# A change to a kernel

A Trainium2 kernel in raw Bass. Each change is traced through the code before it is run; then its result is given, and at the end why.

## The inputs

From the reference program:

~~~python
D_MODEL = 2048
BATCH = 1
SEQ = 256
DEPTH = 2
N_EVEN = (DEPTH + 1) // 2
N_ODD = DEPTH // 2
A_HEADS = 8
A_DK = 128
A_DV = 128
A_QK = A_HEADS * A_DK
A_WIDTH = A_HEADS * A_DV
B_HEADS = 8
B_DK = 128
B_DV = 128
B_QK = B_HEADS * B_DK
B_WIDTH = B_HEADS * B_DV
CONV_K = 4
CHUNK = 64
EVEN_IN = 2 * A_QK + 2 * A_WIDTH + 2 * B_QK + 2 * B_WIDTH + 2 * B_HEADS
EVEN_OUT = A_WIDTH + B_WIDTH
C_HEADS = 16
C_GROUPS = 4
C_HPG = C_HEADS // C_GROUPS
C_DK = 128
C_DV = 128
C_Q = C_HEADS * C_DK
C_KV = C_GROUPS * C_DK
CMP_LEN = 32
CMP_STRIDE = 16
SEL_BLOCK = 64
N_SEL = 8
WINDOW = 512
Q_BLOCK = 128
SEL_Q_BLOCK = 64
SEL_FORCE = 1e4
ODD_IN = C_Q + 6 * C_KV + 3 * C_HEADS
ODD_OUT = C_HEADS * C_DV
D_FF = -(-8 * D_MODEL // (3 * 256)) * 256
NORM_EPS = 1e-6
NEG_INF = -1e30
HEAD_DIM = 64
MIX_WIDTH = D_MODEL // 4
BRANCH_W = MIX_WIDTH // 2
N_HEADS = BRANCH_W // HEAD_DIM
N_IN_PARTS = 8
ROPE_THETA = 10000.0
DIL_PAIRS = ((128, 1), (512, 4), (2048, 16))
DIL_STEPS = 128
def setup_inputs(seed=0):
    out = dict(first_inputs(seed))
    for name, value in second_inputs(seed + 1).items():
        if name != "x":
            out[name + "_2"] = value
    return out
def setup_inputs(seed=0):
    import zlib
    import numpy as np
    out = dict(_drawn_inputs(seed))
    spreads = {}
    factors = {'norm_g_2': 8.0, 'diff_lam_2': 8.0, 'diff_subln_g_2': 50.02, 'final_norm_g_2': 8.061}
    for name, (base, spread) in spreads.items():
        noise = np.random.default_rng([zlib.crc32(name.encode()), seed]).standard_normal(out[name].shape)
        drawn = base * np.exp(spread * noise) if base else spread * noise
        out[name] = __import__('jax').numpy.asarray(drawn.astype(out[name].dtype))
    for name, factor in factors.items():
        out[name] = (out[name] * factor).astype(out[name].dtype)
    return out
~~~

## The kernel

This version passes the check below. Parts that the changes do not touch are left out, as marked.

~~~python
from contextlib import ExitStack
import numpy as np
import concourse.bass as bass
from concourse import mybir
F32 = mybir.dt.float32
F32R = mybir.dt.float32r
ALU = mybir.AluOpType
ACTF = mybir.ActivationFunctionType
AX = mybir.AxisListType.X
D = 2048
NKT = 16
DFF = 5632
SLOT = 1024
NRAW = 4
# ... lines 15 to 20 stand in the diff
LAMBDA = 0.8 - 0.6 * float(np.exp(-0.3))
def constants():
    r = np.arange(128)[:, None]
    t = np.arange(128)[None, :]
    levels = [1, 2, 4, 8, 16, 32, 64]
    wc, mk = [], []
    for m in levels:
        same = (r // (2 * m)) == (t // (2 * m))
        mid = (t // (2 * m)) * 2 * m + m
        second = (t >= mid) & (r >= mid) & (r <= t)
        first = (t < mid) & (r > t) & (r < mid)
        wc.append((same & (second | first)).astype(np.float32))
# ... lines 33 to 36 left out
    out = {
        "c_wc": np.concatenate(wc, 1),
        "c_mk": np.concatenate(mk, 1),
# ... lines 40 to 77 left out
class Steps:
# ... lines 79 to 81 left out
    def inc(self, *name):
        self.n += self.by
        self.line.n += 1
        assert self.at.get(name, self.n) == self.n, name
        self.at[name] = self.n
        self.place[self.n] = self.line.n
        return self.sem, self.by
    def also(self, *name):
        self.at[name] = self.n
    def of(self, *name):
        return self, self.at.get(name, 0)
    def last(self):
        return (self, self.n) if self.n else (None, 0)
class Banks:
# ... lines 96 to 99 left out
        self.now, self.turn, self.stamp, self.before = [None] * 8, [0] * 8, 0, {}
# ... lines 101 to 104 left out
        self.before[name], self.now[b], self.where[name] = self.now[b], name, b
# ... lines 106 to 108 left out
    def ap(self, *name):
        return self.aps[self.where[name]]
    def empty(self, steps, *name):
        up = steps.inc(*name)
        self.emptied[name] = steps.last()
        return up
# ... lines 115 to 119 left out
        self.engine, self.seen = engine, {}
    def wait_ge(self, steps, n):
        if steps is None or isinstance(self.engine, Silent):
            return
        assert n > 0
        place = steps.place[n]
        if place > self.seen.get(id(steps.line), 0):
            self.seen[id(steps.line)] = place
            self.engine.wait_ge(steps.sem, n)
# ... lines 129 to 147 left out
class Order:
    def __init__(self):
        self.steps, self.done, self.prepared, self.slot, self.last_slot = [], {}, 0, 0, 0
    def put(self, *step):
        self.steps.append(step)
        self.done[step] = self.slot
# ... lines 154 to 160 left out
    def prep(self, upto):
        while self.prepared <= min(upto, self.last_slot):
            self.put("prep", self.prepared)
            self.prepared += 1
    def next_slot(self):
        s = self.slot
        self.slot += 1
        self.prep(s + LEAD)
        return s
def pause(n):
    for _ in range(n):
        yield
def drain(g):
    for _ in g:
        pass
def write_order(slots):
    o = Order()
    put, need = o.put, o.need
    o.last_slot = len(slots) - 1
    def together(main, *sides):
        sides = list(sides)
        for _ in main:
            for g in sides:
                next(g, None)
        while sides:
# ... lines 186 to 194 stand in the diff
            yield
        put("sq", st, 0, 3)
        put("sq", st, 1, 3)
        put("pre", st)
        yield
    def cols(st, sink):
        if st == 0:
            put("pool", (4, 5, 6, 7))
            ahead, fed = feed(st), 2
        for c, wd in enumerate(WIDTHS[st]):
            if wd < 64:
# ... lines 206 to 212 left out
            elif c or st == 0:
# ... lines 214 to 227 left out
    def cross(st):
# ... lines 229 to 241 left out
        for j in range(n_tail):
            o.prep(min(s[j] + 3, c[0]))
# ... lines 244 to 267 left out
        for j in range(n_tail):
            row(j, 1)
            if j < 2:
                put("new_h", st, 0, 2 * j)
                put("new_h", st, 0, 2 * j + 1)
                o.prep(c[j + 1])
# ... lines 274 to 623 left out
def build(nc, A, out):
    with ExitStack() as ctx:
        def sb(name, n, dt=F32):
            return ctx.enter_context(nc.sbuf_tensor(name, [128, n], dt))
# ... lines 628 to 634 left out
        UTH = sb("UTH", NKT * 256, F32R)[:].rearrange("p (k n) -> p k n", k=NKT)
        UTL = sb("UTL", NKT * 256, F32R)[:].rearrange("p (k n) -> p k n", k=NKT)
        RAW = [sb(f"RAW{i}", SLOT)[:] for i in range(NRAW)]
        WHL = [(sb(f"WH{i}", SLOT, F32R)[:], sb(f"WL{i}", SLOT, F32R)[:]) for i in range(NW)]
# ... lines 639 to 646 left out
        MK = sb("MK", 8 * 128)[:]
        ONE = sb("ONE", 128)[:]
        SM = sb("SM", 512)[:]
        GP = sb("GP", 96)[:].rearrange("p (v k) -> p v k", v=6)
        ST3 = sb("ST3", 144)[:]
        GN = sb("GN", 2)[:]
        CW = sb("CW", 96)[:].rearrange("p (c j) -> p c j", j=4)
        ident = MK[:, 896:1024]
        PRE = WC[:, 1024:1152].bitcast(F32)
        SUF = WC[:, 896:1024].bitcast(F32)
        PS = ctx.enter_context(nc.psum_tensor("PS", [128, 8, 512], F32))
        banks = Banks([PS[:, i, :] for i in range(8)])
# ... lines 659 to 687 left out
        Y, LTM, S, U = KT, QT, w3(5120, 512, 4), KB
# ... lines 689 to 757 left out
        def qk_of(st, chunk, h, j=0):
# ... lines 759 to 788 left out
        home, before, held = [], [], [None] * (NW + NX)
# ... lines 790 to 795 left out
        def slot_of(s):
            src, kk, wd = slots[s]
            n = kk * wd
            wh, wl = WHL[home[s]]
            if wd < 64:
                both = v3(wh[:, 0:2 * n], kk)
                return v3(RAW[s % NRAW][:, 0:n], kk), both[:, :, 0:wd], both[:, :, wd:2 * wd]
            return (v3(x[:, 0:n], kk) for x in (RAW[s % NRAW], wh, wl))
        pe, act, dve, pool = Line(), Line(), Line(), Line()
        p_mm, p_ut, p_ht, p_gd, p_cv, p_hg, p_ns, p_b2 = (
            steps("s_pe_" + n, pe) for n in ("weights", "operand", "hidden", "gdn", "conv", "hgrn", "nsa", "block2"))
        a_hi, a_ut, a_ff, a_z, a_nm, a_gd, a_cv, a_hg, a_og, a_ns, a_b2 = (
            steps("s_act_" + n, act) for n in ("weights", "operand", "ffn", "sink", "norm", "gdn", "conv", "hgrn",
                                               "gate", "nsa", "block2"))
        v_lo, v_ut, v_ff, v_nm, v_gd, v_cv, v_hg, v_og, v_ns, v_b2, v_rs = (
# ... lines 811 to 814 left out
        d_raw = [steps(f"s_dma_raw{i}", by=16) for i in range(NRAW)]
        d_x = [steps(f"s_dma_x{i}", by=16) for i in range(4)]
        d_first, d_const, d_gb, d_ntab, d_w1, d_tab2, d_out = (
            steps("s_dma_" + n, by=16) for n in ("first", "const", "gain", "nsa_tables", "w1", "tables2", "out"))
        def room_of(s):
            st = min(r for r in row_slots if s <= row_slots[r][-1] + 8)
            return p_mm.of(row_slots[st][KTILES[st] + 33]) if st in (1, 3) else p_ut.of("ot", st, last_ot[st])
# ... lines 822 to 832 left out
        def tensor(e):
            on, do = Turn(e), {}
            def step(f):
                do[f.__name__] = f
# ... lines 837 to 845 left out
            def ut(st, k):
                b = take("ut", st, k)
# ... lines 848 to 850 left out
                on.wait_ge(*d_first.of("gain"))
                for j in range(2):
                    for t in range(2):
                        x = e.transpose(b[:, 256 * j + 128 * t:256 * j + 128 * t + 128],
                                        H[:, t, 128 * (k + j):128 * (k + j) + 128], ident)
                x.then_inc(*p_ut.inc("ut", st, k))
            @step
            def uth(st, q, t):
                b = take("uth", st, q, t)
                on.wait_ge(*h_of(st, t, q))
                for j in range(4):
                    x = e.transpose(b[:, 128 * j:128 * j + 128], H[:, t, 128 * (4 * q + j):128 * (4 * q + j) + 128], ident)
                x.then_inc(*p_ut.inc("uth", st, q, t))
            @step
            def col(st, c, k, s, ts):
                raw, wh, wl = slot_of(s)
                wd = WIDTHS[st][c]
                if k == 0:
# ... lines 869 to 881 stand in the diff
                        e.matmul(o, lh, wh[:, j], start=k + j == 0, stop=False)
                        e.matmul(o, lh, wl[:, j], start=False, stop=False)
                        x = e.matmul(o, ll, wh[:, j], start=False, stop=k + j == NKT - 1)
                x.then_inc(*(p_mm.inc(s) if 1 in ts else p_mm.inc("t0", s)))
            @step
            def nar(st, c, k, s):
                wd = WIDTHS[st][c]
                both = v3(WHL[home[s]][0][:, 0:16 * wd], 8)
                if k == 0:
                    for t in range(2):
                        banks.take([2 * (c % 2) + t], "acc", st, c, t)
                        on.wait_ge(*banks.free("acc", st, c, t))
                acc = banks.ap("acc", st, c, 0)[0:2 * wd, 0:256]
                on.wait_ge(*v_lo.of(s))
                for j in range(8):
                    e.matmul(acc, both[:, j], UTH[:, k + j], start=k + j == 0, stop=False)
                    x = e.matmul(acc, both[:, j], UTL[:, k + j], start=False, stop=k + j == NKT - 1)
                x.then_inc(*p_mm.inc(s))
            @step
            def nar_s(st, c):
# ... lines 902 to 904 left out
                for t in range(2):
                    x = e.transpose(b[:, 128 * t:128 * t + 2 * wd], SPARE[st][0:2 * wd, 128 * t:128 * t + 128],
                                    ident[0:2 * wd, 0:2 * wd])
                x.then_inc(*p_ut.inc("nar", st, c))
            @step
            def row(st, k, hf, s, ts, ns):
                raw, wh, wl = slot_of(s)
                xh, xl = (HTH[:, k], HTL[k // 32][:, k % 32]) if st in (1, 3) else (UTH[:, k], UTL[:, k])
                on.wait_ge(*v_lo.of(s))
                if st in (1, 3):
                    on.wait_ge(*v_ff.of("ht", st, k // 4, 1))
                else:
                    on.wait_ge(*v_ut.of("ot", st, k - k % 2))
                for t in ts:
                    for n in ns:
# ... lines 920 to 925 left out
                        e.matmul(o, lh, wh[:, 0, cs], start=k == (0 if hf else LEFT[st][0]), stop=False)
                        e.matmul(o, lh, wl[:, 0, cs], start=False, stop=False)
                        x = e.matmul(o, ll, wh[:, 0, cs], start=False, stop=k == (KTILES[st] - 1 if hf else LEFT[st][-1]))
                x.then_inc(*(p_mm.inc("t0", s) if 1 not in ts else p_mm.inc("n0", s) if 1 not in ns else p_mm.inc(s)))
            @step
            def ot(st, k):
                b = take("ot", st, k)
                for t in range(2):
                    if st == 0:
                        on.wait_ge(*v_og.of("o", k // 8, k % 8 // 4, t))
                    elif st == 2:
                        on.wait_ge(*g_ns.of("o", k // 4, t, 2))
                    elif st == 4:
# ... lines 939 to 941 left out
                for j in range(2):
                    for t in range(2):
                        x = e.transpose(b[:, 256 * j + 128 * t:256 * j + 128 * t + 128], operand_of(st, k + j, t), ident)
                x.then_inc(*p_ut.inc("ot", st, k))
            @step
            def ht(st, q, t):
# ... lines 948 to 950 left out
                for j in range(4):
                    x = e.transpose(b[:, 128 * j:128 * j + 128], g[:, 128 * j:128 * j + 128], ident)
# ... lines 953 to 1256 left out
            def pl_t(br, par, i):
# ... lines 1258 to 1260 left out
                for j in range(2):
                    for k in range(i + 1):
                        c = 128 * ((i + 1) * j + k)
                        x = e.transpose(b[:, c:c + 128], P[:, j, 128 * k:128 * k + 128], ident)
# ... lines 1265 to 1288 left out
            def df_t(h, i):
# ... lines 1290 to 1292 left out
                for k in range(i + 1):
                    x = e.transpose(b[:, 128 * k:128 * k + 128], P[:, 0, 128 * k:128 * k + 128], ident)
# ... lines 1295 to 1321 left out
                e.matmul(b[:, 128:256], ONE, L[:, 256:384], start=False, stop=True)
                x = e.matmul(b[:, 256:384], SUFI, L[:, 256:384], start=True, stop=True)
                x.then_inc(*p_b2.inc("st_a", h))
            @step
            def st_o(h):
                Zs, L = stick_of(h)
                c = 1536 + 64 * h
                b = take("st_o", h)
                on.wait_ge(*g_b2.of("st_w", h))
                on.wait_ge(*a_z.of("z2", 5, 3, 1))
                e.matmul(b[:, 0:64], L[:, 0:128], Z2[:, 0, c:c + 64], start=True, stop=True)
# ... lines 1333 to 1341 stand in the diff
        def scalar(e):
            on, do = Turn(e), {}
            def step(f):
                do[f.__name__] = f
            @step
            def prep(s):
                raw, wh, wl = slot_of(s)
                on.wait_ge(*d_raw[s % NRAW].of(s))
                if before[s] is not None:
                    on.wait_ge(*p_mm.of(before[s]))
                if home[s] >= NW:
# ... lines 1353 to 1359 stand in the diff
                    e.activation(UTH[:, k + j], b[:, 256 * j:256 * j + 256], ACTF.Copy,
                                 scale=GP[:, st, k + j:k + j + 1]).then_inc(*a_ut.inc("ut", st, k, j))
            @step
            def uth(st, q, t):
                b = banks.ap("uth", st, q, t)
                on.wait_ge(*p_ut.of("uth", st, q, t))
                for j in range(4):
                    kk = 4 * q + j
                    e.activation(UTH[:, kk, 128 * t:128 * t + 128], b[:, 128 * j:128 * j + 128], ACTF.Copy,
                                 scale=GP[:, st, kk:kk + 1]).then_inc(*a_ut.inc("uth", st, q, t, j))
            @step
            def ot(st, k):
                on.wait_ge(*p_ut.of("ot", st, k))
                gain = GN[:, k // 8:k // 8 + 1] if st == 0 else 1.0
                e.activation(UTH[:, k:k + 2], v3(banks.ap("ot", st, k), 2), ACTF.Copy,
                             scale=gain).then_inc(*a_ut.inc("ot", st, k))
# ... lines 1376 to 1381 left out
            def sink(dst, st, c, t, col):
                on.wait_ge(*p_mm.of(col_end[st, c]))
                on.wait_ge(*g_rs.of("r", "pre", st))
                e.activation(dst, banks.ap("acc", st, c, t)[:, 0:WIDTHS[st][c]], ACTF.Copy,
                             scale=HR[:, t:t + 1]).then_inc(*banks.empty(a_z, "acc", st, c, t))
                a_z.also(*col)
            @step
            def nar_t(st, c):
                wd = WIDTHS[st][c]
                on.wait_ge(*p_mm.of(col_end[st, c]))
                e.activation(SPARE[st][0:2 * wd, 0:256], banks.ap("acc", st, c, 0)[0:2 * wd, 0:256],
                             ACTF.Copy).then_inc(*banks.empty(a_z, "acc", st, c, 0))
            @step
            def nar_s(st, c):
                wd = WIDTHS[st][c]
                on.wait_ge(*p_ut.of("nar", st, c))
                e.activation(v3(SPARE[st][:, 256:256 + 2 * wd], 2), v3(banks.ap("acc", st, c, 1)[:, 0:256], 2)[:, :, 0:wd],
                             ACTF.Copy).then_inc(*a_z.inc("nar", st, c))
            @step
            def z(a, t):
                c, (a, b) = [(c, x) for c, x in enumerate(EVEN) if x[0] == a][0]
                if b - a < 64:
                    on.wait_ge(*v_ut.of("acc", 0, c, 1))
                    on.wait_ge(*g_rs.of("r", "pre", 0))
                    S2 = v3(SPARE[0][:, 256:256 + 2 * (b - a)], 2)
                    e.activation(zcol(t, a, b - a), S2[:, t], ACTF.Copy, scale=HR[:, t:t + 1]).then_inc(*a_z.inc("z", a, t))
# ... lines 1408 to 1414 left out
            def n(a, t):
                c, (a, b) = [(c, x) for c, x in enumerate(NSA) if x[0] == a][0]
                if b - a < 64:
                    on.wait_ge(*v_ut.of("acc", 2, c, 1))
                    on.wait_ge(*g_rs.of("r", "pre", 2))
                    S2 = v3(SPARE[2][:, 256:256 + 2 * (b - a)], 2)
                    e.activation(ZN[:, t, a:b], S2[:, t], ACTF.Copy, scale=HR[:, t:t + 1]).then_inc(*a_z.inc("n", a, t))
# ... lines 1422 to 1424 left out
            def z2(st, part, t):
# ... lines 1426 to 1430 left out
                e.activation(Z2[:, t, 512 * part:512 * part + 256], banks.ap("acc", st, c, t)[:, 0:256], ACTF.Copy,
                             scale=HR[:, t:t + 1]).then_inc(*a_z.inc("z2", st, part, t))
            @step
            def gate(st, c, t):
# ... lines 1435 to 1439 left out
                e.activation(G[q % 2][t], banks.ap("acc", st, c, t), ACTF.Silu,
                             scale=HR[:, t:t + 1]).then_inc(*banks.empty(a_ff, "acc", st, c, t))
            @step
            def ht(st, q, t):
                on.wait_ge(*p_ht.of(st, q, t))
                e.activation(HTH[:, 4 * q:4 * q + 4, 128 * t:128 * t + 128], v3(banks.ap("ht", st, q, t), 4),
                             ACTF.Copy).then_inc(*a_ff.inc("ht", st, q, t))
            @step
            def stat(st, t, part):
                on.wait_ge(*row_end(st, t, part))
                for n in (2 * part, 2 * part + 1):
# ... lines 1451 to 1453 left out
                    up = banks.empty(a_nm, "row", st, t, n) if n % 2 else a_nm.inc("ms", st, t, n)
                    e.activation(JUNK, banks.ap("row", st, t, n), ACTF.Square,
                                 accum_out=MSQ[:, 4 * t + n:4 * t + n + 1]).then_inc(*up)
            @step
            def table():
                on.wait_ge(*d_const.of("all"))
                e.activation(WC, WORK[:, 0:1152], ACTF.Copy).then_inc(*a_gd.inc("wc"))
            @step
            def gates_e():
# ... lines 1463 to 1465 left out
                e.activation(GEB, Z[:, :, 8200:8208], ACTF.Exp, scale=-1.0).then_inc(*a_gd.inc("eb"))
                on.wait_ge(*v_gd.of("ax"))
                e.activation(GE1, GAX, ACTF.Exp, scale=-1.0).then_inc(*a_gd.inc("e1"))
# ... lines 1469 to 1478 left out
            def cv_tap(hf, part, pr):
# ... lines 1480 to 1487 left out
                for j in range(2):
                    ch = 8 * part + 4 * hf + 2 * pr + j
                    e.activation(f[:, 2 * pr + j], b[:, 256 * j:256 * j + 256], ACTF.Copy,
                                 scale=CW[:, ch, 3:4]).then_inc(*a_cv.inc("tap", hf, part, pr, j))
# ... lines 1492 to 1497 left out
            def cv_out(hf, part, t):
# ... lines 1499 to 1501 left out
                e.activation(dst, banks.ap("cv_out", hf, part, t), ACTF.Copy).then_inc(*banks.empty(a_cv, "cv_out", hf, part, t))
# ... lines 1503 to 1507 left out
            def heads(out, x, scale, *name):
                for h in range(4):
                    up = a_gd.inc(*name) if h == 3 else a_gd.inc(*name, h)
                    e.activation(out[:, h], x if len(x.shape) == 2 else x[:, h], ACTF.Copy,
                                 scale=scale[:, h:h + 1]).then_inc(*up)
# ... lines 1513 to 1534 left out
            def gd_b(hf, i):
# ... lines 1536 to 1538 left out
                e.activation(KT, v3(banks.ap("kT", hf, i), 4), ACTF.Copy).then_inc(*banks.empty(a_gd, "kT", hf, i))
                on.wait_ge(*p_gd.of("qT", hf, i))
                e.activation(QT, v3(banks.ap("qT", hf, i), 4), ACTF.Copy).then_inc(*banks.empty(a_gd, "qT", hf, i))
            @step
            def gd_t(hf, i):
                on.wait_ge(*p_gd.of("xT", hf, i))
                e.activation(XX[:, :, 0], v3(banks.ap("xT", hf, i), 4), ACTF.Copy).then_inc(*banks.empty(a_gd, "xT", hf, i))
            @step
            def gd_u(hf, i):
                if i == 1:
                    on.wait_ge(*p_gd.of("w", hf, i))
                    e.activation(WT, v3(banks.ap("w", hf, i), 4), ACTF.Copy).then_inc(*banks.empty(a_gd, "w", hf, i))
# ... lines 1551 to 1553 left out
                e.activation(U, v3(banks.ap("u", hf, i), 4), ACTF.Copy).then_inc(*banks.empty(a_gd, "u", hf, i))
# ... lines 1555 to 1559 left out
            def gd_s(hf, i):
                on.wait_ge(*p_gd.of("qeT", hf, i))
                e.activation(QT, v3(banks.ap("qeT", hf, i), 4), ACTF.Copy).then_inc(*banks.empty(a_gd, "qeT", hf, i))
            @step
            def gd_o(hf, i):
                on.wait_ge(*p_gd.of("o", hf, i))
                e.activation(zcol(i, 4096 + 512 * hf, 512), banks.ap("o", hf, i), ACTF.Copy).then_inc(*banks.empty(a_gd, "o", hf, i))
# ... lines 1567 to 1586 left out
            def hg_x(hf):
                on.wait_ge(*a_hg.of("abs", hf))
                e.activation(HLN[hf], HLN[hf], ACTF.Exp, scale=-1.0).then_inc(*a_hg.inc("exp", hf))
# ... lines 1590 to 1594 left out
            def hg_k(hf):
                on.wait_ge(*v_hg.of("sp", hf))
                e.activation(HKK, HKK, ACTF.Exp, scale=-1.0).then_inc(*a_hg.inc("kk", hf))
# ... lines 1598 to 1600 left out
                e.activation(HLF[hf][0], Z[:, :, 1024 + 512 * hf:1536 + 512 * hf], ACTF.Copy).then_inc(*a_hg.inc("hi", hf))
            @step
            def hg_e(hf, n):
                on.wait_ge(*v_hg.of("lf", hf))
                on.wait_ge(*p_hg.of("qk", hf, n))
                e.activation(HQK[n % 2], v3(banks.ap("hqk", hf, n)[:, 0:256], 2), ACTF.Copy).then_inc(*banks.empty(a_hg, "hqk", hf, n))
# ... lines 1607 to 1610 left out
            def hg_s(hf, n):
                if UNITS[n][1] == 1:
                    on.wait_ge(*p_hg.of("s7", hf, n))
                    e.activation(AT[2], banks.ap("h7", hf, n)[:, 0:128], ACTF.Copy).then_inc(*banks.empty(a_hg, "h7", hf, n))
                    a_hg.also("a7", hf, n)
            @step
            def hg_v(hf, n):
                h, i = UNITS[n]
                on.wait_ge(*p_hg.of("v", hf, n))
                e.activation(zcol(i, 512 * hf + 128 * h, 128), banks.ap("hv", hf, n)[:, 0:128], ACTF.Copy).then_inc(*banks.empty(a_hg, "hv", hf, n))
            @step
            def cm_t(part):
# ... lines 1623 to 1627 left out
                for pr in range(2):
                    on.wait_ge(*p_ns.of("cm_t", part, pr))
                    e.activation(CT[:, 2 * pr:2 * pr + 2], v3(banks.ap("cm_t", part, pr), 2), ACTF.Copy).then_inc(*banks.empty(a_ns, "cm_t", part, pr))
            @step
            def cm_g(part):
# ... lines 1633 to 1635 left out
                e.activation(HE, banks.ap("cm_h", part)[:, 0:60], ACTF.Exp, scale=-1.0).then_inc(*a_ns.inc("he", part))
            @step
            def cm_o(part):
                b = banks.ap("cm_o", part)
                on.wait_ge(*p_ns.of("cm_o", part))
                if part == 0:
                    e.activation(KC.rearrange("p j g -> p (j g)"), b[:, 0:60], ACTF.Copy).then_inc(*banks.empty(a_ns, "cm_o", part))
                else:
                    e.activation(VC[0:15], v3(b[0:15, :], 4), ACTF.Copy).then_inc(*banks.empty(a_ns, "cm_o", part))
            @step
            def gt():
                on.wait_ge(*a_z.of("n", 5120, 1))
                e.activation(GT, ZN[:, :, 5120:5168], ACTF.Exp, scale=-1.0).then_inc(*a_ns.inc("gt"))
            @step
            def kt(g, br):
# ... lines 1651 to 1654 left out
                e.activation(NK2[g % 2][:, br], banks.ap("kt", g, br)[:, 0:256], ACTF.Copy).then_inc(*banks.empty(a_ns, "kt", g, br))
            @step
            def qt(g, i):
# ... lines 1658 to 1660 left out
                e.activation(NQ[2 * (g % 2) + i], v3(banks.ap("qt", g, i), 4), ACTF.Copy,
                             scale=QSCALE).then_inc(*banks.empty(a_ns, "qt", g, i))
# ... lines 1663 to 1675 left out
            def pt(g, i, br):
# ... lines 1677 to 1684 left out
                for kk in range(1 if br == 0 else i + 1):
                    on.wait_ge(*p_ns.of("pt", g, i, br, kk))
                    e.activation(T[0:n, 4 * kk:4 * kk + 4], v3(banks.ap("pt", g, i, br, kk)[0:n, :], 4),
                                 ACTF.Copy).then_inc(*banks.empty(a_ns, "pt", g, i, br, kk))
            @step
            def feat(st, chunk):
                dst = feature_of(st, chunk)
                for a in (0, 2):
                    on.wait_ge(*p_b2.of("feat", st, chunk, a))
                    e.activation(dst[:, a:a + 2], v3(banks.ap("feat", st, chunk, a), 2),
                                 ACTF.Copy).then_inc(*banks.empty(a_b2, "feat", st, chunk, a))
# ... lines 1696 to 1703 left out
            def pl_t(br, par, i):
                P, T, s, nk = plain_of(br, par, i)
                on.wait_ge(*p_b2.of("pl_t", br, par, i))
                e.activation(T, banks.ap("pl_t", br, par, i)[:, 0:256 * (i + 1)], ACTF.Copy).then_inc(*banks.empty(a_b2, "pl_t", br, par, i))
            @step
            def gate2(st, chunk):
                c = PARTS2.index(chunk)
                for i in range(2):
                    e.activation(gate2_of(chunk, i), banks.ap("acc", st, c, i)[:, 256:512], ACTF.Silu,
                                 scale=HR[:, i:i + 1]).then_inc(*banks.empty(a_b2, "acc", st, c, i))
                    a_b2.also("gate", st, chunk, i)
# ... lines 1715 to 1726 left out
            def df_t(h, i):
                P, T, s, nk = diff_of(h, i)
                on.wait_ge(*p_b2.of("df_t", h, i))
                e.activation(T, banks.ap("df_t", h, i)[:, 0:nk], ACTF.Copy).then_inc(*banks.empty(a_b2, "df_t", h, i))
            @step
            def df_o(h, i):
# ... lines 1733 to 1735 left out
                e.activation(Y2[:, i, 64 * h:64 * h + 64], banks.ap("df_o", h, i)[:, 0:64], ACTF.Copy,
                             scale=s[:, 4:5]).then_inc(*banks.empty(a_b2, "df_o", h, i))
# ... lines 1738 to 1742 left out
            def st_z(h):
# ... lines 1744 to 1746 left out
                e.activation(L, b, ACTF.Abs, scale=0.125).then_inc(*a_b2.inc("st_abs", h))
                e.activation(Zs, b, ACTF.Copy, scale=0.125).then_inc(*banks.empty(a_b2, "st_z", h))
                on.wait_ge(*a_b2.of("st_abs", h))
                e.activation(L, L, ACTF.Exp, scale=-1.0).then_inc(*a_b2.inc("st_e", h))
# ... lines 1751 to 1758 left out
                on.wait_ge(*v_b2.of("st_min", h))
                e.activation(L, Zs, ACTF.Exp).then_inc(*a_b2.inc("st_x", h))
            @step
            def fin_q(t, n):
                on.wait_ge(*h_of(6, t, n))
                on.wait_ge(*a_nm.last())
                e.activation(JUNK, H[:, t, 512 * n:512 * n + 512], ACTF.Square,
                             accum_out=HSQ[:, 4 * t + n:4 * t + n + 1]).then_inc(*a_nm.inc("sq", 6, t, n))
            @step
            def fin_y(t):
                on.wait_ge(*g_rs.of("r", "pre", 6, t))
# ... lines 1770 to 1775 stand in the diff
        def vector(e):
            on, do = Turn(e), {}
            def step(f):
                do[f.__name__] = f
            @step
            def prep(s):
                raw, wh, wl = slot_of(s)
                on.wait_ge(*a_hi.of(s))
                e.tensor_tensor(wl, raw, wh.bitcast(F32), ALU.subtract).then_inc(*v_lo.inc(s))
            def rstd(o, ss, n, gain, *key):
# ... lines 1786 to 1792 stand in the diff
                                       in1=UTH[:, k].bitcast(F32), op0=ALU.mult, op1=ALU.subtract)
                e.scalar_tensor_tensor(out=UTL[:, k + 1], in0=b[:, 256:512], scalar=GP[:, st, k + 1:k + 2],
                                       in1=UTH[:, k + 1].bitcast(F32), op0=ALU.mult,
                                       op1=ALU.subtract).then_inc(*banks.empty(v_ut, "ut", st, k))
            @step
            def uth(st, q, t):
                b = banks.ap("uth", st, q, t)
                on.wait_ge(*a_ut.of("uth", st, q, t, 3))
                for j in range(4):
                    kk, cs = 4 * q + j, slice(128 * t, 128 * t + 128)
                    up = banks.empty(v_ut, "uth", st, q, t) if j == 3 else v_ut.inc("uth", st, q, t, j)
                    e.scalar_tensor_tensor(out=UTL[:, kk, cs], in0=b[:, 128 * j:128 * j + 128],
                                           scalar=GP[:, st, kk:kk + 1], in1=UTH[:, kk, cs].bitcast(F32),
                                           op0=ALU.mult, op1=ALU.subtract).then_inc(*up)
            @step
            def ot(st, k):
                on.wait_ge(*a_ut.of("ot", st, k))
                b, hi, lo = v3(banks.ap("ot", st, k), 2), UTH[:, k:k + 2].bitcast(F32), UTL[:, k:k + 2]
                up = banks.empty(v_ut, "ot", st, k)
                if st == 0:
                    e.scalar_tensor_tensor(out=lo, in0=b, scalar=GN[:, k // 8:k // 8 + 1], in1=hi, op0=ALU.mult,
                                           op1=ALU.subtract).then_inc(*up)
                else:
                    e.tensor_tensor(lo, b, hi, ALU.subtract).then_inc(*up)
# ... lines 1817 to 1824 left out
            def nar_s(st, c):
# ... lines 1826 to 1828 left out
                e.tensor_tensor(S2, S2, v3(banks.ap("acc", st, c, 1)[:, 0:256], 2)[:, :, wd:2 * wd],
                                ALU.add).then_inc(*banks.empty(v_ut, "acc", st, c, 1))
            @step
            def mul(st, c, t):
# ... lines 1833 to 1839 left out
                v_ff.also("mul", st, q, t)
            @step
            def ht(st, q, t):
                lo = HTL[q // 8][:, 4 * q % 32:4 * q % 32 + 4, 128 * t:128 * t + 128]
                on.wait_ge(*a_ff.of("ht", st, q, t))
                e.tensor_tensor(lo, v3(banks.ap("ht", st, q, t), 4),
                                HTH[:, 4 * q:4 * q + 4, 128 * t:128 * t + 128].bitcast(F32),
                                ALU.subtract).then_inc(*banks.empty(v_ff, "ht", st, q, t))
# ... lines 1848 to 1854 left out
            def tmp_n(st, t, n):
                hc = H[:, t, 512 * n:512 * n + 512]
                on.wait_ge(*(p_mm.of("n0", row_slots[5][-1]) if (st, t, n) == (5, 1, 2) else row_end(st, t, n // 2)))
                if st >= 4:
                    e.tensor_tensor(hc, banks.ap("row", st, t, n), hc, ALU.add).then_inc(*banks.empty(v_nm, "row", st, t, n))
                    v_nm.also("h", st + 1, t, n)
# ... lines 1861 to 1866 left out
                up = v_nm.inc("tmp", st, t, n) if n % 2 else banks.empty(v_nm, "row", st, t, n)
                e.tensor_tensor(TMPN[t][n], banks.ap("row", st, t, n), GB[:, 512 * n:512 * n + 512], ALU.mult).then_inc(*up)
# ... lines 1869 to 1895 left out
            def cv_tap(hf, part, pr):
# ... lines 1897 to 1899 left out
                for j in range(2):
                    h = 2 * pr + j
                    ch = 8 * part + 4 * hf + h
                    for d in range(1, 4):
                        if d > 1:
                            on.wait_ge(*v_cv.last())
                        up = banks.empty(v_cv, "cv_tap", hf, part, pr) if (j, d) == (1, 3) else v_cv.inc("tap", hf, part, h, d)
                        e.scalar_tensor_tensor(out=f[:, h, d:256], in0=b[:, 256 * j:256 * j + 256 - d],
                                               scalar=CW[:, ch, 3 - d:4 - d], in1=f[:, h, d:256], op0=ALU.mult,
                                               op1=ALU.add).then_inc(*up)
# ... lines 1910 to 1944 left out
            def gd_d(hf, i):
# ... lines 1946 to 1948 left out
                e.tensor_tensor(XX[:, :, 1], rep(ident, 4), LTM, ALU.subtract).then_inc(*v_gd.inc("xx", hf, i))
# ... lines 1950 to 1955 left out
            def gd_x(hf, i, l):
                on.wait_ge(*p_gd.of("x", hf, i, l))
                on.wait_ge(*(v_gd.of("x", hf, i, l - 1, 1) if l > 1 else v_gd.of("xx", hf, i)))
                if l == 6:
                    e.tensor_tensor(XX[:, :, 1], XX[:, :, 1], v3(banks.ap("x", hf, i, l, 0), 4),
                                    ALU.subtract).then_inc(*banks.empty(v_gd, "x", hf, i, l, 0))
                    return
                for j in range(2):
                    o = XX[:, 2 * j:2 * j + 2].rearrange("p h x n -> p (h x n)")
                    e.tensor_tensor(o, o, banks.ap("x", hf, i, l, j), ALU.subtract).then_inc(*banks.empty(v_gd, "x", hf, i, l, j))
            @step
            def gd_s(hf, i):
                on.wait_ge(*p_gd.of("s", hf, i))
                on.wait_ge(*a_gd.of("u", hf, i))
                e.tensor_tensor(U, U, v3(banks.ap("s", hf, i), 4), ALU.subtract).then_inc(*banks.empty(v_gd, "s", hf, i))
# ... lines 1971 to 1997 left out
            def hg_d(hf):
# ... lines 1999 to 2004 left out
                e.scalar_tensor_tensor(out=x, in0=x, scalar=0.0, in1=HLN[hf], op0=ALU.min, op1=ALU.subtract).then_inc(*v_hg.inc("lf", hf))
            @step
            def hg_h(hf):
                hi, lo = HLF[hf]
                on.wait_ge(*a_hg.of("hi", hf))
                e.tensor_tensor(lo, Z[:, :, 1024 + 512 * hf:1536 + 512 * hf], hi.bitcast(F32),
                                ALU.subtract).then_inc(*v_hg.inc("lo", hf))
# ... lines 2012 to 2103 left out
            def sm(g, i, br):
# ... lines 2105 to 2107 left out
                if br == 0:
                    e.tensor_reduce(mx, P, AX, ALU.max).then_inc(*v_ns.inc("mx", g, i, br))
                    on.wait_ge(*v_ns.last())
                    e.tensor_tensor(P, P, bc(mx, 15), ALU.subtract).then_inc(*v_ns.inc("xm", g, i))
# ... lines 2112 to 2200 left out
            def lam():
# ... lines 2202 to 2208 left out
                e.tensor_tensor(LAMV[:, 4:5], LAMV[:, 3:4], LAMV[:, 2:3], ALU.subtract).then_inc(*v_b2.inc("lam_d"))
# ... lines 2210 to 2253 left out
            def st_a(h):
                Zs, L = stick_of(h)
                on.wait_ge(*p_b2.of("st_a", h))
                e.tensor_tensor(Zs, Zs, banks.ap("st_a", h)[:, 0:384], ALU.subtract).then_inc(*banks.empty(v_b2, "st_a", h))
# ... lines 2258 to 2260 left out
            def fin_g(t, n):
                on.wait_ge(*d_gb.of(4))
                on.wait_ge(*p_ut.of("ot", 5, 2))
# ... lines 2264 to 2281 left out
        def gpsimd(e):
            on, do = Turn(e), {}
# ... lines 2284 to 2322 left out
            def tables_n():
# ... lines 2324 to 2326 left out
                e.dma_start(POS, A["pos"]).then_inc(*d_ntab.inc("pos"))
                e.dma_start(W2, A["nsa_cmp_w2"][0].rearrange("c p n -> p c n")).then_inc(*d_ntab.inc("w2"))
                e.dma_start(DB, A["c_db"]).then_inc(*d_ntab.inc("db"))
                e.dma_start(SM[:, 200:320], A["c_dc"]).then_inc(*d_ntab.inc("dc"))
                e.dma_start(SM[:, 320:440], A["c_mc"]).then_inc(*d_ntab.inc("all"))
            @step
            def cm_w(part):
                on.wait_ge(*(p_ns.of("cm_h", 0) if part else row_end(1, 1, 1)))
                e.dma_start(W1, A["nsa_cmp_w1"][0, part].rearrange("(l p) n -> p l n", p=128)).then_inc(*d_w1.inc(part))
# ... lines 2336 to 2354 left out
            def tables_2():
                stream_made(4)
                for dst, name in ((RT, "c_r32"), (RT16, "c_r16"), (LC, "c_lc"), (CA, "c_ca"), (LTT, "c_lt")):
                    e.dma_start(dst, A[name]).then_inc(*d_tab2.inc(name))
                e.dma_start(SLN, A["diff_subln_g_2"][0].partition_broadcast(128)).then_inc(*d_tab2.inc("sln"))
                e.dma_start(LAM, A["diff_lam_2"][0].rearrange("a b -> (a b)").partition_broadcast(128)).then_inc(*d_tab2.inc("all"))
# ... lines 2361 to 2363 left out
            def gate2(st, chunk):
                if (st, chunk) == (5, 1):
# ... lines 2366 to 2369 left out
                    g_b2.also("gate")
# ... lines 2371 to 2386 left out
            e.memset(one_b, 1.0).then_inc(*g_nm.inc("one"))
            on.wait_ge(*g_nm.of("mhalf"))
            for name, *a in ORDER:
                if name in do:
                    do[name](*a)
        def sync(e):
            on = Turn(e)
            def load(s):
                src, kk, wd = slots[s]
                if s >= NRAW:
                    on.wait_ge(*v_lo.of(s - NRAW))
# ... lines 2398 to 2405 stand in the diff
            for s in range(NRAW, 10):
                load(s)
            e.dma_start(MK[:, 0:896], A["c_mk"][:, 0:896]).then_inc(*d_const.inc("mk"))
            e.dma_start(WORK[:, 0:1152], A["c_wc"]).then_inc(*d_const.inc("wc"))
            e.dma_start(ONE, A["c_one"]).then_inc(*d_const.inc("one"))
            for dst, name in ((DTB, "gdn_dt_bias"), (NEA, "gdn_a_log")):
                e.dma_start(dst, A[name][0].partition_broadcast(128)).then_inc(*d_const.inc(name))
            for i, name in enumerate(("hgrn_norm_g", "gdn_norm_g")):
                e.dma_start(GN[:, i:i + 1], A[name][0].unsqueeze(1)).then_inc(*d_const.inc(name))
            e.dma_start(MKT, A["c_mt"]).then_inc(*d_const.inc("mt"))
            e.dma_start(CW, A["conv_w"]).then_inc(*d_const.inc("all"))
# ... lines 2417 to 2437 left out
def kernel(**inputs):
# ... lines 2439 to 2444 left out
    host["g_pre"] = np.ascontiguousarray(pre.reshape(6, 16, 128).transpose(2, 0, 1))
# ... lines 2446 to 2451 left out
    arrays, A = {}, {}
    for name, a in host.items():
        arrays[f"in_{name}"] = a
        A[name] = nc.dram_tensor(f"in_{name}", a.shape, mybir.dt.from_np(a.dtype), kind="ExternalInput").ap()
    out = nc.dram_tensor("out_0", (1, 256, 2048), F32, kind="ExternalOutput").ap()
    build(nc, A, out)
    r = _run(nc, [arrays], core_ids=[0])
    return r.results[0]["out_0"]
~~~

## The check

Each version is built for the chip and then run in the instruction-level simulator with its race detector on. The run must end, and the outputs must be finite and agree with the reference within bounds. A version can fail by a data race, a semaphore race, a deadlock, NaN or inf, wrong values, a read of memory that it has not written, or a refusal by the build. The simulator fills memory that was never written with NaN and refuses most reads of bytes that still belong to an earlier tile. The race detector takes semaphore waits and drains, with what follows from them, as order. Queue order serves between TensorE's matmuls and transposes, except in the row-tile case below; on another engine it does not order a compute instruction's write after an earlier compute instruction's read, whatever the distance. It also counts as data races, when nothing orders them, two engines on one PSUM bank and 32-partition quadrant, reads included; two matmuls from different row tiles of one tiling mode into one bank and quadrant; and two Pool instructions in which different Q7 cores both read or both write the same 16 partitions, the cores being counted from each operand's start partition. A wait on an engine's compute instruction covers its earlier compute instructions. Most reads of SBUF or PSUM bytes last written under another tensor's name are refused, padding included.

## Change 1, to the kernel above

~~~diff
--- before.py
+++ after.py
@@ -15,6 +15,7 @@
 NW = 3
 LEAD = 2
 NX = 6
+WARM = 10
 EPS = 1e-6
 QSCALE = 128 ** -0.5
 CHUNKS_EVEN = 8208
@@ -186,9 +187,13 @@
             sides = [g for g in sides if next(g, "end") != "end"]
     def feed(st):
         put("ut", st, 0)
-        o.prep(0)
+        o.prepared = 1
+        put("first", 0)
+        put("first", 1)
         for k in range(2, NKT, 2):
             put("ut", st, k)
+            if k == 2:
+                put("wait", 9)
             if k > 2 and k % 4 == 0:
                 put("sq", st, 0, k // 4 - 1)
                 put("sq", st, 1, k // 4 - 1)
@@ -869,13 +874,17 @@
                     for t in ts:
                         banks.take([2 * (c % 2) + t], "acc", st, c, t)
                         on.wait_ge(*banks.free("acc", st, c, t))
-                on.wait_ge(*v_lo.of(s))
-                if st == 0:
-                    on.wait_ge(*v_ut.of("ut", st, k))
-                else:
+                if st:
                     for t in ts:
                         on.wait_ge(*v_ut.of("uth", st, k // 4, t))
+                elif s:
+                    on.wait_ge(*v_ut.of("ut", st, k))
+                if s:
+                    on.wait_ge(*v_lo.of(s))
                 for j in range(2):
+                    if s == 0:
+                        on.wait_ge(*v_ut.of("first", j))
+                        on.wait_ge(*v_lo.of("first", j))
                     for t in ts:
                         o = banks.ap("acc", st, c, t)[:, 0:wd]
                         lh, ll = UTH[:, k + j, 128 * t:128 * t + 128], UTL[:, k + j, 128 * t:128 * t + 128]
@@ -1333,9 +1342,12 @@
                 e.matmul(b[:, 64:128], L[:, 128:256], Z2[:, 0, c:c + 64], start=True, stop=False)
                 x = e.matmul(b[:, 64:128], L[:, 256:384], Z2[:, 1, c:c + 64], start=False, stop=True)
                 x.then_inc(*p_b2.inc("st_o", h))
+            @step
+            def wait(n):
+                for _ in range(n):
+                    e.transpose(PS[:, 3, 0:128], ident, ident)
             on.wait_ge(*d_first.of("gain"))
-            for _ in range(24):
-                e.transpose(PS[:, 3, 0:128], ident, ident)
+            do["wait"](WARM)
             for name, *a in ORDER:
                 if name in do:
                     do[name](*a)
@@ -1353,7 +1365,20 @@
                     on.wait_ge(*room_of(s))
                 e.activation(wh, raw, ACTF.Copy).then_inc(*a_hi.inc(s))
             @step
+            def first(j):
+                raw, wh, wl = slot_of(0)
+                on.wait_ge(*p_ut.of("ut", 0, 0))
+                if j == 0:
+                    for i in range(2):
+                        e.activation(UTH[:, i], banks.ap("ut", 0, 0)[:, 256 * i:256 * i + 256], ACTF.Copy,
+                                     scale=GP[:, 0, i:i + 1]).then_inc(*a_ut.inc("ut", 0, 0, i))
+                    on.wait_ge(*d_raw[0].of(0))
+                e.activation(wh[:, j], raw[:, j], ACTF.Copy).then_inc(*a_hi.inc("first", j))
+                a_hi.also(0)
+            @step
             def ut(st, k):
+                if k == 0:
+                    return
                 b = banks.ap("ut", st, k)
                 on.wait_ge(*p_ut.of("ut", st, k))
                 for j in range(2):
@@ -1770,6 +1795,8 @@
                 for n in (2, 0):
                     on.wait_ge(*v_nm.of("g", t, n))
                     e.activation(TMPN[t][n], TMPN[t][n], ACTF.Copy, scale=HR[:, t:t + 1]).then_inc(*a_nm.inc("y", t, n))
+            e.dma_start(ident, A["c_mk"][:, 896:1024]).then_inc(*d_first.inc("ident"))
+            e.dma_start(GP, A["g_pre"]).then_inc(*d_first.inc("gain"))
             for name, *a in ORDER:
                 if name in do:
                     do[name](*a)
@@ -1786,7 +1813,21 @@
                 e.tensor_scalar(o, ss, 1.0 / (n * gain * gain), EPS / (gain * gain), ALU.mult,
                                 ALU.add).then_inc(*v_rs.inc("x", *key))
             @step
+            def first(j):
+                raw, wh, wl = slot_of(0)
+                b = banks.ap("ut", 0, 0)
+                on.wait_ge(*a_ut.of("ut", 0, 0, 1))
+                up = banks.empty(v_ut, "ut", 0, 0) if j else v_ut.inc("first", 0)
+                e.scalar_tensor_tensor(out=UTL[:, j], in0=b[:, 256 * j:256 * j + 256], scalar=GP[:, 0, j:j + 1],
+                                       in1=UTH[:, j].bitcast(F32), op0=ALU.mult, op1=ALU.subtract).then_inc(*up)
+                v_ut.also("first", j)
+                on.wait_ge(*a_hi.of("first", j))
+                e.tensor_tensor(wl[:, j], raw[:, j], wh[:, j].bitcast(F32), ALU.subtract).then_inc(*v_lo.inc("first", j))
+                v_lo.also(0)
+            @step
             def ut(st, k):
+                if k == 0:
+                    return
                 b = banks.ap("ut", st, k)
                 on.wait_ge(*a_ut.of("ut", st, k, 1))
                 e.scalar_tensor_tensor(out=UTL[:, k], in0=b[:, 0:256], scalar=GP[:, st, k:k + 1],
@@ -2398,8 +2439,6 @@
                 e.dma_start(v3(RAW[s % NRAW][:, 0:kk * wd], kk), src).then_inc(*d_raw[s % NRAW].inc(s))
             x = A["x"].rearrange("o (t p) n -> p (o t) n", p=128)
             o = out.rearrange("o (t p) n -> p (o t) n", p=128)
-            e.dma_start(ident, A["c_mk"][:, 896:1024]).then_inc(*d_first.inc("ident"))
-            e.dma_start(GP, A["g_pre"]).then_inc(*d_first.inc("gain"))
             for n in range(4):
                 e.dma_start(H[:, :, 512 * n:512 * n + 512], x[:, :, 512 * n:512 * n + 512]).then_inc(*d_x[n].inc("x"))
                 load(n)
~~~

### Trace

1. Hunks in the diff's order.
 - `WARM = 10`, a constant.
 - `feed`: `o.prep(0)` becomes `o.prepared = 1` plus steps ("first", 0) and ("first", 1). ("wait", 9) follows ("ut", 0, 2).
 - Tensor `col`: waits regrouped, and slot 0 gets per-j waits on `v_ut` and `v_lo`.
 - Tensor `wait`: n transposes into `PS[:, 3, 0:128]`, 10 before ORDER and 9 inside it, in place of 24.
 - Scalar `first`: writes `UTH[:, 0:2]` and half j of slot 0's `wh`, with `a_ut` and `a_hi`. `ut` returns at k == 0.
 - Scalar prologue: DMAs of `ident` and `GP` on `d_first`.
 - Vector `first`: writes `UTL[:, j]` and `wl[:, j]`, with `v_ut` and `v_lo`. `ut` returns at k == 0.
 - Sync: the two `d_first` DMAs go.

2. Order of steps. `feed(0)` emits ut 0, first 0, first 1, ut 2, wait 9, then ut 4 and on. With `prepared` at 1, the first `next_slot` returns 0 and calls `prep(2)`, which emits prep 1 and prep 2. Prep 0 is never emitted, and `first` has to replace all its effects: `wh`, `wl`, `a_hi` name 0 and `v_lo` name 0. The body of `need` is left out, so whether it looks up ("prep", 0) cannot be read. No printed line does.

3. Do the names resolve? `step` stores into `do` and returns nothing, so the local name `wait` is None, but the call is `do["wait"](WARM)`. In `for name, *a in ORDER`, ("wait", 9) reaches tensor's `wait(n)` with n = 9. Scalar and vector each have `first(j)`; tensor has none among its printed lines and skips it. No printed step of another engine is called `wait`.

4. ACT, first(0). It waits `p_ut.of("ut", 0, 0)`, which covers PE's four transposes into the bank of ("ut", 0, 0). The two activations read columns 0:256 and 256:512 and write `UTH[:, 0]` and `UTH[:, 1]`. They increment under ("ut", 0, 0, 0) and ("ut", 0, 0, 1), the names the old `ut` used. Then comes `d_raw[0].of(0)`, value 16 from one DMA, and `wh[:, 0]`. The increment ("first", 0) makes `a_hi` 1, and `also(0)` maps name 0 to 1. In first(1), `wh[:, 1]` is written, `a_hi` goes to 2 and name 0 maps to 2. Old prep's wait on `before[0]` is gone. Slot 0 is the first slot and has no earlier user, and its room wait applied only to homes at or above NW.

5. Shapes. `slot_of(0)` gives views with kk rows, and `col` takes `wh[:, j]` for j in 0 and 1. Two j halves therefore cover exactly what slot 0's matmuls read. The dtypes are those of the old prep: F32R out, F32 raw in, and a bitcast on the DVE read.

6. DVE, first(0). It waits `a_ut` ("ut", 0, 0, 1), so both ACT reads of the bank have finished before DVE reads half 0. ACT's next work, the copy into `wh`, is all SBUF. Is there an ACT and DVE collision on that bank? No: ACT does not touch it again in first(1). `GP` and `UTH[:, 0]` are ready through the same chain. `v_ut` goes to 1. DVE then waits `a_hi` 1 and writes `wl[:, 0]`, and `v_lo` goes to 1. The raw bytes landed before ACT's increment, so DVE's read is ordered too.
 first(1): `banks.empty(v_ut, "ut", 0, 0)` makes `v_ut` 2 after the last read of the bank, and `v_ut.also("first", 1)` maps to 2. `wl[:, 1]` follows `a_hi` 2, and `v_lo` goes to 2. Neither instruction reads a result of its DVE neighbour or writes what that neighbour reads or writes, so no same-engine hazard arises.

7. Builder assertions. `inc` asserts only on its own names, in `first` ("first", 0), ("first", 1), ("ut", 0, 0), ("ut", 0, 0, 0) and ("ut", 0, 0, 1), each incremented once in a pass on its semaphore. `also` rebinds (0,) from 1 to 2 with no assertion. Could a reader get the early value 1? `load(4)` waits `v_lo.of(0)` before reloading RAW[0] and needs 2. The sync function runs either after vector, or with the table the silent pass left; both give 2. `place[2]` exists, so `wait_ge` accepts it. RAW[0] is then overwritten only after both DVE subtractions, and those follow both ACT copies.

8. PE `col`, slot 0. Here st = 0 and s = 0, so both outer branches are skipped. For j = 0 the waits are `v_ut` 1 and `v_lo` 1: DVE places 1 and 2. Matmuls read `UTH[:, 0]`, `UTL[:, 0]`, `wh[:, 0]` and `wl[:, 0]`. `UTH[:, 0]` and `wh[:, 0]` are ACT's, ordered through DVE's waits on ACT. For j = 1 the waits are places 3 and 4, before any index-1 operand. The `Line` bookkeeping skips only places already passed.
 Slot 1 at k = 2 waits ("ut", 0, 2) and `v_lo.of(1)`. A middle column with k = 0 and s > 0 waits ("ut", 0, 0), `v_ut` 2, and its own `v_lo`. For st > 0 the `uth` waits stay, and s is nonzero there, so `v_lo.of(s)` stays too.

9. PE `wait` in mid-stream. Bank 3 belongs to "acc" with c % 2 = 1 and t = 1, while the pool is 4 to 7 and column 0 uses banks 0 and 1. The nine transposes come after ut 2 and before column 1 first takes bank 3. Before that, only the warm-up wrote it, on the same engine with a full 128-row tile, so queue order serves. Column 1's first matmul has `start` at k + j == 0 and overwrites. Its reader waits on a later PE increment, which covers these transposes. `ident` was loaded before the warm-up through `d_first` "gain".

10. Moved DMAs. ACT issues a plain SBUF load, which the Trainium skill (DMA: Bandwidth & Descriptors) gives as HWDGE, legal for SP and ACT. Both share `d_first`, counts 16 and 32. The same page warns that a partial count proves nothing; the printed waits are on "gain", the full 32, so neither transfer can be mistaken for the other. `MK[:, 0:896]` from sync does not overlap 896:1024. `GP` readers on ACT and DVE sit behind `p_ut`, and PE had waited 32 before its first transpose.

11. Is there a cycle? ACT issues its DMAs before any wait in its ORDER loop. PE waits for them, warms, then does ut 0, which needs x. ACT first(0) needs ut 0 and RAW[0]; sync issues that load without waiting, since s < NRAW. DVE needs ACT. PE's ut 2 and later need pool banks, released by DVE first(1) and after, none of which needs a PE step that comes later. No cycle appears.

12. Weighing. No fault was found. The riskiest new access is PE's read of `wh[:, 1]` and `wl[:, 1]` after a split preparation, closed by `on.wait_ge(*v_lo.of("first", j))` inside the j loop. Next is the release of RAW[0], closed by `v_lo.also(0)` ending at 2. What remains open is the unseen part of `Order` and the slot tables, which might want ("prep", 0). The forecast is that the version passes.

Verdict before the run: it passes the check (chance of passing: 91 in 100).

### Result

The version passed the check. It also gave the right result on a Trainium2 chip.

## Why change 1 passed

A near version failed with a data race:

~~~text
PsumBankConflict: PSUM bank conflict (core 0): DVE READ(PS) and the earlier Activation READ(PS) both use PSUM bank 4, partitions 0-31, and nothing orders them: the earlier instruction is Activation instruction #4 and engine DVE is only synchronized with Activation instructions through #3.
Prior Instruction I-1868 : ACT Activation out=[dt.float32r@UTH_set+256:[[4096, 128], [1, 256]]] in=[dt.float32@PS_set+2304:[[4096, 128], [1, 256]], 0, dt.float32@GP_set+1:[[96, 128], [1, 1]], 0] func=ActivationFunctionType.Copy  update:S[s_act_operand]++1
[cut]
~~~

From that version to this one:

~~~diff
--- before.py
+++ after.py
@@ -1817,5 +1817,5 @@
                 raw, wh, wl = slot_of(0)
                 b = banks.ap("ut", 0, 0)
-                on.wait_ge(*a_ut.of("ut", 0, 0, j))
+                on.wait_ge(*a_ut.of("ut", 0, 0, 1))
                 up = banks.empty(v_ut, "ut", 0, 0) if j else v_ut.inc("first", 0)
                 e.scalar_tensor_tensor(out=UTL[:, j], in0=b[:, 256 * j:256 * j + 256], scalar=GP[:, 0, j:j + 1],
~~~

The point that the near version got wrong is the split evacuation of `("ut", 0, 0)`, where without the right wait DVE could start on half 0 while ACT is still reading half 1. Both halves of `banks.ap("ut", 0, 0)` lie in one PSUM bank. ACT's loop over `i` reads columns 0:256 and then 256:512, and `first(0)` on DVE reads 0:256. `on.wait_ge(*a_ut.of("ut", 0, 0, 1))` holds DVE until the second ACT read has completed.

The near version waited for `("ut", 0, 0, j)`. At j = 0 that covers only the first read. The message fits: ACT's input at `PS_set+2304` is 4 × 512 + 256, column 256 of bank 4. DVE was synchronized only through Activation #3, and this read is #4. With ACT's two DMAs as #1 and #2, the first read is #3.

The deciding rule is in the message and in the skill page on PSUM: two engines on one bank and quadrant must be ordered, disjoint columns and read against read included. The kernel before the change had the same protection in DVE's `ut`: `a_ut.of("ut", st, k, 1)`.

The other split operands are covered by `v_ut.of("first", j)` and `v_lo.of("first", j)` before PE's matmuls. `v_lo.also(0)` finally maps slot 0 to 2, so `load(4)` waits for both subtractions.

The trace in hindsight. The forecast was right. Step 6 decided it: it found DVE waiting for both ACT reads of the bank and asked about the collision directly. The recounts hold: `v_ut` and `v_lo` each end at 2, DVE places 1 to 4, `d_first` 16 then 32, and `prep(2)` emitting 1 and 2. 

Step 2 left open whether the unseen `need` wants ("prep", 0); the build and the run settle that it causes no failure. Step 11's "released by DVE first(1) and after" rests on the left-out `take` code. The pool names four banks, so if each `ut` takes a fresh one, ut 2, 4 and 6 need no release. The absence of a deadlock is settled by the run.

To carry over. When a PSUM evacuation shared by ACT and DVE is split into halves for earlier starts, check that the second engine waits for the first engine's last access to the whole bank and quadrant, not only to its own columns.
